# Two-layer hybrid encoder with two attentions, gated bidirectional recurrence and feed-forward

A Trainium2 kernel in Tile, and a series of changes to it. Each change is traced through the code, then its result is given.

Each of the `DEPTH = 2` layers projects a normalised input, runs two kinds of attention and a bidirectional gated recurrence (`scan_c`), and then applies an output projection and a feed-forward block. Weights and activations are split into `hi` and `lo` parts so that `mm3` forms each product from three matmuls that accumulate in PSUM. TensorE does the matmuls and transposes, ScalarE the activations and many PSUM copies, and the Vector engine and GpSimd the elementwise work, with intermediate results stored to DRAM tiles. `scan_c` carries chunk states in `st` and drives its generators `front`, `scores` and `output` by `CSEQ`; `tail` ends a layer and, in the last one, stores `out`. Tiles come from pools whose tags share a fixed number of slots, and the framework derives semaphore waits from the reads and writes of those tiles.

## The inputs

The reference program's inputs, by name, type and shape:

~~~text
x: float32 [1, 1024, 1024]
c: float32 [1, 1024]
w_mod: float32 [2, 1024, 6144]
b_mod: float32 [2, 6144]
w_in: float32 [2, 1024, 3072]
a_qk_norm: float32 [2, 2, 64]
diff_lambda: float32 [2, 4, 32]
diff_subln: float32 [2, 64]
hgrn_lower_bounds: float32 [2, 256]
hgrn_norm: float32 [2, 64]
w_out: float32 [2, 1024, 1024]
w_ff1: float32 [2, 1024, 4096]
w_ff2: float32 [2, 4096, 1024]
final_norm: float32 [1024]
~~~

## The kernel

This version passes the check below. Parts that the changes do not touch are left out, as marked.

~~~python
import math
from contextlib import ExitStack
import numpy as np
import concourse.bass as bass
import concourse.tile as tile
from concourse import mybir
from concourse._compat import with_exitstack
F32 = mybir.dt.float32
F32R = mybir.dt.float32r
I32 = mybir.dt.int32
AF = mybir.ActivationFunctionType
ALU = mybir.AluOpType
AX = mybir.AxisListType
PSUM = bass.MemoryType.PSUM
DRAM = bass.MemoryType.DRAM
P = 128
D = 1024
S = 1024
KT = D // P
HALF = 512
NFF = 4 * D // P
DEPTH = 2
EPS = 1e-6
FORGET_FLOOR = 1e-6
TINY = 1e-37
CH = 128
NCH = S // CH
LEVELS = (128, 64, 32, 16)
MID = 8
QSCALE = 2.0 ** -24
CSEQ = "fofsffosffsf"
NIN = 3
MB = 3
WAT = 4
LH = 8
OPRE = (3, 4, 5)
DEFER = (True, False)
MODAUX = 0
MACT = ()
OPN = (((0, 3, 6), False, (1, 3, 5)), ((), False, ()))
TAILW = 256
LAG = 99
NEARLY = 2
FINPE = ()
ONPE = ()
LOPOOL = ((), ())
NIP = ()
ZB = 0
FORD = "xawn"
HP = {"C": 1000, "in": 1000, "post": 1000, "start": 3000}
ORDER = """b0 m lm v0 m B00 v1 bk1 m bq1 m bk2 B10 bq2 B20 lb m ff m fb m ci ak aq0 aq1
aq2 m cq0 cg0 cq1 cg1 C A00 A10 A20 A01 A11 A21 B01 B21 B11"""
RAWA = 1
BPOOL = ((1, 1, 1), (1, 1, 1))
MWB = 2
STB = 2
QSTB, KSTB, PB, PTB, T2B, WB, NB, RAWF, WFB = 4, 2, 3, 6, 6, 3, 3, 2, 4
NLEV = len(LEVELS)
SWAP16 = [(i + 16) % 32 for i in range(32)]
T_AQ, T_AK, T_BQ, T_BK, T_CQ, T_CG = 0, 3, 4, 7, 10, 12
# ... lines 61 to 75 left out
def halves(L):
    u = np.arange(CH)
    first = u % L < L // 2
    return u[first], u[~first]
# ... lines 80 to 135 left out
def tile_hybrid_encoder(ctx: ExitStack, tc: tile.TileContext, I, out, depth=DEPTH, dbg=None):
    nc = tc.nc
    dma = nc.sync.dma_start
    from contextlib import nullcontext
    def hp(k):
        return tc.high_priority(offset=HP[k]) if k in HP else nullcontext()
    nc.scalar.preload_act_table_set("natural_log_exp_and_others")
    dram = ctx.enter_context(tc.tile_pool(name="dram", bufs=1, space=DRAM))
    const = ctx.enter_context(tc.tile_pool(name="const", bufs=1, side="left"))
    psmm = ctx.enter_context(tc.tile_pool(name="psmm", bufs=2, space=PSUM))
    psS = ctx.enter_context(tc.tile_pool(name="psS", bufs=2, space=PSUM))
    psx = ctx.enter_context(tc.tile_pool(name="psx", bufs=2, space=PSUM))
    def mmt():
        return psmm.tile([P, HALF], F32, name="mm", tag="mm")
    def auxt():
        return psx.tile([P, HALF], F32, name="aux", tag="aux")
    def big():
        return psS.tile([P, S], F32, name="S", tag="S")
    cst = const.tile([P, 3, P], F32, name="cst")
    ident, ones, bones = cst[:, 0, :], cst[:, 1, :], cst[:, 2, :]
    sel = const.tile([8, 4, P], F32, name="sel")
    fing = const.tile([P, KT], F32, name="fing")
    modc = [const.tile([P, 48], F32, name=f"modc{l}") for l in range(depth)]
    def load_constants():
        dma(modc[0], I["b_mod"][0])
        dma(sel, I["sel"])
        dma(fing, I["fin"])
        for l in range(1, depth):
            dma(modc[l], I["b_mod"][l])
    def sigmoid_parts(pool, z, n, tag, bufs=None):
        a = pool.tile([P, n], F32, name="sg_a", tag=tag, bufs=bufs)
        nc.scalar.activation(a, z, AF.Abs)
        nc.scalar.activation(a, a, AF.Exp, scale=-1.0)
        nc.scalar.activation(a, a, AF.Ln, bias=1.0)
        nc.vector.scalar_tensor_tensor(a, z, 0.0, a, op0=ALU.min, op1=ALU.subtract)
        return a
    cond = const.tile([P, KT], F32, name="cond")
    cin = const.tile([P, KT], F32, name="cin")
# ... lines 174 to 178 left out
    def modulation(l, pool, pieces, on_act):
        for pc_ in pieces:
            acc = pool.tile([P, HALF], F32, name="macc", tag="macc", bufs=1)
            for kt in range(KT):
                w = pool.tile([P, HALF], F32, name="mw", tag="mw", bufs=MWB)
# ... lines 184 to 196 left out
            if not DEFER[l]:
                modulation_sums()
    def modulation_sums():
        while mod_pending:
            l, pc_, acc = mod_pending.pop(0)
            with hp("mod"):
                ps = (mmt, auxt)[MODAUX]()
                for j in range(4):
                    nc.tensor.matmul(ps[:, j:j + 1], acc[:, j * P:(j + 1) * P], ones[:, 0:1], start=True, stop=True)
            m = modc[l][:, pc_ * 4:pc_ * 4 + 4]
            nc.vector.tensor_add(m, m, ps[:, 0:4])
            if pc_ // 2 in (1, 4):
                nc.vector.tensor_scalar_add(m, m, 1.0)
    mod_pending = []
    def modulation_start(l, pool, hook):
        cw = pool.tile([P, KT, 32], F32, name="cw", tag="cw", bufs=1)
# ... lines 213 to 215 left out
        for j in range(KT):
            w = pool.tile([P, KT, 2 * P], F32, name="mw8", tag="mw8", bufs=MB)
# ... lines 218 to 223 left out
            rows = pool.tile([P, 2 * P], F32, name="mrow", tag="mrow", bufs=2)
            nc.scalar.copy(rows, ps[:, 0:2 * P])
            pt = auxt()
            for i in range(2):
                nc.tensor.matmul(pt[:, i:i + 1], rows[:, i * P:(i + 1) * P], ones[:, 0:1], start=True, stop=True)
            m = m2[:, :, j:j + 1]
            nc.vector.tensor_add(m, m, pt[:, 0:2].unsqueeze(2))
            yield j
    raw_bufs = [2]
    lo_eng = [nc.vector]
    def wunit(pool, src):
        if isinstance(pool, list):
            pool.append(pool.pop(0))
            pool = pool[-1]
        raw = pool.tile([P, D], F32, name="w_raw", tag="w_raw", bufs=raw_bufs[0])
        dma(raw, src)
        hi = pool.tile([P, D], F32R, name="w_hi", tag="w_hi")
        nc.scalar.copy(hi, raw)
        lo = pool.tile([P, D], F32R, name="w_lo", tag="w_lo")
        lo_eng[0].tensor_sub(lo, raw, hi.bitcast(F32))
        return hi, lo
    def mm3(ps, wh, wl, ah, al, first, last):
        nc.tensor.matmul(ps, wh, ah, start=first, stop=False)
        nc.tensor.matmul(ps, wh, al, start=False, stop=False)
        nc.tensor.matmul(ps, wl, ah, start=False, stop=last)
    def split(dst_hi, dst_lo, src, eng=None):
        nc.scalar.copy(dst_hi, src)
        (eng or nc.gpsimd).tensor_sub(dst_lo, src, dst_hi.bitcast(F32))
    def rstd_tile(ps, scale, m, y, t, eng, eps=EPS):
        nc.vector.tensor_scalar(m, ps, -0.5 * scale, -0.5 * eps, op0=ALU.mult, op1=ALU.add)
        nc.scalar.activation(y, m, AF.Ln, scale=-2.0)
        nc.scalar.activation(y, y, AF.Exp, scale=-0.5)
        nc.scalar.activation(t, y, AF.Square)
        eng.tensor_mul(t, t, m)
        nc.vector.scalar_tensor_tensor(y, t, 1.5, y, op0=ALU.add, op1=ALU.mult)
        return y
    def norm_tiles(pool):
        return (pool.tile([P, HALF], F32, name="n_acc", tag="n2"), pool.tile([P, HALF], F32, name="n_y", tag="n_y", bufs=1),
                pool.tile([P, HALF], F32, name="n_t2", tag="n2"))
    def norm_stats(pool, xh, pst, sqtag="n2", on_pe=False, cs=slice(0, HALF), tiles=None, pooladd=()):
        if tiles is None:
            acc = pool.tile([P, HALF], F32, name="n_acc", tag="n2")
        else:
            acc, y, t = tiles
        acc, ps = acc[:, cs], pst()[:, cs]
        for j in range(KT):
            sq = acc
            if j > 0:
                sq = pool.tile([P, HALF], F32, name="n_sq", tag=sqtag, bufs=2 if sqtag == "ffr" else None)[:, cs]
            nc.scalar.activation(sq, xh[j][:, cs], AF.Square)
            if on_pe:
                nc.tensor.matmul(ps, ones, sq, start=j == 0, stop=j == KT - 1)
            elif j > 0:
                (nc.gpsimd if j in pooladd else nc.vector).tensor_add(acc, acc, sq)
        if not on_pe:
            nc.tensor.matmul(ps, ones, acc, start=True, stop=True)
        if tiles is None:
            y = pool.tile([P, HALF], F32, name="n_y", tag="n_y", bufs=1)
            t = pool.tile([P, HALF], F32, name="n_t2", tag="n2")
        return rstd_tile(ps, 1.0 / D, acc, y[:, cs], t[:, cs], nc.vector)
    def norm_out(hpool):
        return [hpool.tile([P, KT, HALF], F32R, name=n, tag="h") for n in ("h_hi", "h_lo")]
    def norm_apply(pool, hpool, xh, y, l, which, inplace, onpool=(), cs=slice(0, HALF), dst=None):
        sh, sc = modc[l][:, 24 * which:24 * which + 8], modc[l][:, 24 * which + 8:24 * which + 16]
        hi, lo = dst or norm_out(hpool)
        for j in range(KT):
            x, h, o = xh[j][:, cs], hi[:, j, cs], lo[:, j, cs]
            t = x if inplace else pool.tile([P, HALF], F32, name="n_t", tag="n2")[:, cs]
            c, b = sc[:, j:j + 1], sh[:, j:j + 1]
            nc.vector.scalar_tensor_tensor(t, x, c, y, op0=ALU.mult, op1=ALU.mult)
            nc.scalar.activation(h, t, AF.Identity, bias=b)
            if j in onpool:
                nc.scalar.activation(t, t, AF.Identity, bias=b)
                nc.gpsimd.tensor_sub(o, t, h.bitcast(F32))
            else:
                nc.vector.scalar_tensor_tensor(o, t, b, h.bitcast(F32), op0=ALU.add, op1=ALU.subtract)
        return hi, lo
    def norm_mod(pool, hpool, xh, l, which, pst, inplace, onpool=(), on_pe=False, pooladd=()):
        return norm_apply(pool, hpool, xh, norm_stats(pool, xh, pst, on_pe=on_pe, pooladd=pooladd), l, which, inplace, onpool)
    def dt_(name, shape):
        return dram.tile(shape, F32, name=name)
# ... lines 305 to 321 left out
    def proj_feat(h, wts):
        ps = mmt()
        hi, lo = h
        for kt in range(KT):
            wh, wl = wts[0][:, kt * P:(kt + 1) * P], wts[1][:, kt * P:(kt + 1) * P]
            mm3(ps, wh, wl, hi[:, kt, :], lo[:, kt, :], kt == 0, kt == KT - 1)
        return ps
    def proj_tok(hT, units, t0):
        ps = mmt()
        hi, lo = hT[t0 // 4]
        for tt in range(t0, t0 + 2):
            ts = slice((tt % 4) * P, (tt % 4 + 1) * P)
            o = ps[:, (tt - t0) * 256:(tt - t0 + 1) * 256]
            for kt in range(KT):
                uh, ul = units[kt // 4]
                ws = slice((kt % 4) * 256, (kt % 4 + 1) * 256)
                nc.tensor.matmul(o, hi[:, kt, ts], uh[:, ws], start=kt == 0, stop=False)
                nc.tensor.matmul(o, hi[:, kt, ts], ul[:, ws], start=False, stop=False)
                nc.tensor.matmul(o, lo[:, kt, ts], uh[:, ws], start=False, stop=kt == KT - 1)
        return ps
    def rope_store(tp, z, sh, cosT, sinT, hs, dst):
        nc.vector.stream_shuffle(sh, z, SWAP16)
        nc.gpsimd.tensor_mul(sh, sh, sinT[:, hs])
        nc.gpsimd.tensor_mul(z, z, cosT[:, hs])
        nc.gpsimd.tensor_add(z, z, sh)
        hi = tp.tile([P, HALF], F32R, name="r_hi", tag="thi", bufs=2)
        lo = tp.tile([P, HALF], F32R, name="r_lo", tag="tlo", bufs=2)
        split(hi, lo, z)
        dma(dst[0, :, hs], hi.bitcast(F32))
        dma(dst[1, :, hs], lo.bitcast(F32))
    def a_post(tp, pt, ps, gcol, cosT, sinT, half, dst):
        hs = slice(half * HALF, (half + 1) * HALF)
        z = tp.tile([P, HALF], F32, name="z", tag="t2")
        nc.scalar.copy(z, ps)
        sq = tp.tile([P, HALF], F32, name="zsq", tag="t2")
        nc.scalar.activation(sq, z, AF.Square)
        mp = mmt()
        nc.tensor.matmul(mp, bones, sq, start=True, stop=True)
        y = tp.tile([P, HALF], F32, name="zy", tag="t2")
        t = tp.tile([P, HALF], F32, name="zt", tag="t2")
        rstd_tile(mp, 1.0 / 64, sq, y, t, nc.vector)
        nc.vector.scalar_tensor_tensor(z, z, gcol, y, op0=ALU.mult, op1=ALU.mult)
        rope_store(tp, z, t, cosT, sinT, hs, dst)
    def b_post(tp, zp, ps, scale, cosT, sinT, half, dst):
        hs = slice(half * HALF, (half + 1) * HALF)
        z = zp.tile([P, HALF], F32, name="z", tag="t2")
        nc.scalar.activation(z, ps, AF.Copy, scale=scale)
        t = tp.tile([P, HALF], F32, name="zt", tag="t2")
        rope_store(tp, z, t, cosT, sinT, hs, dst)
    def v_post(tp, ps, tt, heads, s):
        hd = tp.tile([P, 4, 2, 64], F32, name="v_st", tag="st", bufs=STB)
        nc.scalar.copy(hd.rearrange("p h t c -> p t h c"), ps.rearrange("p (t h c) -> p t h c", t=2, h=4))
        for k, h in enumerate(heads):
            dma(s.v[h][:, tt:tt + 2, :], hd[:, k])
    def sm_scores(qs, ks, sl):
        sp = big()
        for hh in range(2):
            for i, q in enumerate(qs):
                nc.tensor.matmul(sp[:, hh * HALF:(hh + 1) * HALF], q[:, sl], ks[:, hh * HALF:(hh + 1) * HALF],
                                 start=i == 0, stop=i == len(qs) - 1)
        return sp
    def sm_exp(ap, sp, nm, z):
        nc.vector.tensor_reduce(nm, sp, axis=AX.X, op=ALU.max, negate=True)
        p = ap["P"].tile([P, S], F32, name="pr", tag="pr")
        nc.scalar.activation(p, sp, AF.Exp, bias=nm, accum_out=z)
        return p
    def token_rows(ap, rr, func, scale, bank):
        nc.tensor.transpose(bank[0:8, 0:P], rr, ident)
        rt = ap["tp"].tile([8, P], F32, name="rt", tag="rt", bufs=1)
        nc.scalar.activation(rt, bank[0:8, 0:P], func, scale=scale)
        return rt
    def transpose_out(p, pt, qb, engines):
        for g in range(2):
            tp = auxt()
            for j in range(4):
                kt = g * 4 + j
                nc.tensor.transpose(tp[:, j * P:(j + 1) * P], p[:, kt * P:(kt + 1) * P], ident)
            engines[g](pt[g][:, :, qb * P:(qb + 1) * P], tp.rearrange("p (j q) -> p j q", j=4))
    def pv(vt, pts, o, hp):
        ps = auxt()
        for kt in range(KT):
            for c in range(2):
                nc.tensor.matmul(ps[64 * c:64 * c + 64, 0:256], vt[:, kt, :], pts[c][kt // 4][:, kt % 4, :],
                                 start=kt == 0, stop=kt == KT - 1)
        nc.scalar.copy(o[64 * hp:64 * hp + 64, 0:256], ps[0:64, 0:256])
        nc.vector.tensor_copy(o[64 * hp:64 * hp + 64, 256:512], ps[64:128, 0:256])
    def load_v(ap, s, h):
        vt = ap["V"].tile([P, KT, 64], F32, name="vt", tag="vt")
        dma(vt, s.v[h])
        return vt
    def o_store(tp, o, cs, l, row, hq):
        n = 256
        hi = tp.tile([P, n], F32R, name="o_hi", tag="ahi", bufs=1)
        lo = tp.tile([P, n], F32R, name="o_lo", tag="alo", bufs=1)
        split(hi, lo, o[:, cs])
        ds = slice(hq * HALF + cs.start, hq * HALF + cs.stop)
        dma(scr[l].o[row][0, :, ds], hi.bitcast(F32))
        dma(scr[l].o[row][1, :, ds], lo.bitcast(F32))
    def pt_tiles(ap):
        return [ap["PT"].tile([P, 4, 256], F32, name="pt", tag="pt", bufs=PTB) for _ in range(2)]
    def attention_a(ap, l, heads, hq):
        s = scr[l]
        hs = slice(hq * HALF, (hq + 1) * HALF)
        for h in heads:
            g = h // 3
            if ap.get("ag") != (g, hq):
                ap["ag"] = (g, hq)
                ks = ap["kst"].tile([P, S], F32R, name="ks", tag="kst")
# ... lines 430 to 433 left out
            if h % 2 == 0:
                ap["o"] = ap["O"].tile([P, HALF], F32, name="o", tag="o")
                ap["rr"] = ap["sm"].tile([P, 8], F32, name="rr", tag="rr", bufs=2)
# ... lines 437 to 439 left out
            for i in range(2):
                q = ap["qst"].tile([P, HALF], F32R, name="qs", tag="qst")
# ... lines 442 to 445 left out
            for qp in range(2):
                pts.append(pt_tiles(ap))
                for qb in range(2):
                    b = 2 * qp + qb
                    c = (h % 2) * 4 + b
                    col = ap["sm"].tile([P, 4], F32, name="col", tag="col")
# ... lines 452 to 466 left out
    def attention_b(ap, l, lamc, subg, heads, hq):
        s = scr[l]
        hs = slice(hq * HALF, (hq + 1) * HALF)
        for h in heads:
            if h % 2 == 0:
                ap["o"] = ap["O"].tile([P, HALF], F32, name="o", tag="o")
                ap["rr"] = ap["sm"].tile([P, 8], F32, name="rr", tag="rr", bufs=2)
# ... lines 474 to 476 left out
            for c in range(2):
                r0 = ((2 * h + c) % 4) * 32
                ks = ap["kst"].tile([P, S], F32R, name="ks", tag="kst")
                qs = ap["qst"].tile([P, HALF], F32R, name="qs", tag="qst")
# ... lines 481 to 487 left out
            for qp in range(2):
                pts.append(pt_tiles(ap))
                for qb in range(2):
# ... lines 491 to 493 left out
                    col = ap["sm"].tile([P, 4], F32, name="col", tag="col")
# ... lines 495 to 511 left out
            if h % 2 == 1:
                tp = ap["tp"]
                rt = token_rows(ap, rr, AF.Square, math.sqrt(64 * EPS), auxt())
                for q in range(2):
                    cs = slice(q * 256, q * 256 + 256)
                    sq, y, t = [tp.tile([P, 256], F32, name="oq", tag="at1", bufs=3) for _ in range(3)]
# ... lines 518 to 526 left out
    def silu_store(tp, ps, half, dst, scale):
        hs = slice(half * HALF, (half + 1) * HALF)
        z = tp.tile([P, HALF], F32, name="z", tag="t2")
        nc.scalar.copy(z, ps)
        a = sigmoid_parts(tp, z, HALF, "t2")
        nc.scalar.activation(a, a, AF.Exp)
        nc.vector.scalar_tensor_tensor(z, z, scale, a, op0=ALU.mult, op1=ALU.mult)
        dma(dst[:, hs], z)
    def gates_store(tp, ps, tt, d, s, lb, lolb):
        n = HALF
        z = tp.tile([P, n], F32, name="z", tag="t2")
        nc.scalar.copy(z, ps)
        a = sigmoid_parts(tp, z, n, "t2")
        def two(t):
            return t.rearrange("p (t c) -> p t c", t=2)
        def bc(t):
            return t.unsqueeze(1).to_broadcast([P, 2, 256])
# ... lines 544 to 549 left out
        for i, t in enumerate((a, z)):
            st = tp.tile([P, 2, 2, 2, P], F32R, name="g_st", tag="st", bufs=STB)
            src = t.rearrange("p (t r c) -> p t r c", t=2, r=2)
            split(st[:, :, :, 0, :], st[:, :, :, 1, :], src)
            for pr in range(2):
                dma(s.lf[pr][tt:tt + 2, :, d, 2 * i:2 * i + 2, :].rearrange("t p k c -> p t k c"),
                    st.bitcast(F32)[:, :, pr, :, :])
    def scan_c(cf, cp, l, hgain, fronts_done):
        s = scr[l]
        NC = I["scm"].shape[2]
        NK = I["sck"].shape[2]
        LB = 64 * NLEV
        def rounded(name, src, n):
            t = cf.tile([P, 2, n], F32R, name=name, tag=name, bufs=1)
            for d in range(2):
                ld = cf.tile([P, n], F32, name="c_ld", tag="lf2")
                dma(ld, src[d])
                nc.vector.tensor_copy(t[:, d, :], ld)
            return t
        scm = rounded("scm", I["scm"], NC)
        sck = rounded("sck", I["sck"], NK)
        sct = rounded("sct", I["sct"], P)
        idr = sck[:, 0, NK - P:]
        onr = cf.tile([P, 2], F32R, name="onr", tag="onr", bufs=1)
        nc.vector.tensor_copy(onr, ones[:, 0:2])
        scl = cp.tile([P, NLEV + 2, P], I32, name="scl", tag="scl", bufs=1)
        dma(scl, I["scl"])
        st = cp.tile([P, 2, 2, NCH, P], F32, name="st", tag="st", bufs=1)
        nc.gpsimd.memset(st.rearrange("p a b c e -> p (a b c e)"), 0.0)
        dg = cp.tile([P, 2, 2, P], F32, name="dg", tag="dg", bufs=1)
        nc.gpsimd.memset(dg.rearrange("p a b t -> p (a b t)"), 0.0)
        for i in range(NCH - 1):
            ch = (i, NCH - 1 - i)
            lf = cf.tile([P, 2, 2, 4, P], F32R, name="lf1", tag="lf2")
            vv = cp.tile([P, 2, 2, P], F32, name="vv1", tag="vp2")
            for d in range(2):
                for pr in range(2):
                    dma(lf.bitcast(F32)[:, d, pr, :, :], s.lf[pr][ch[d], :, d, :, :])
                dma(vv[:, d, :, :], s.cv[ch[d]].rearrange("p (a b) -> p a b", a=2))
            es = mmt()
            tot = mmt()
            for d in range(2):
                o = es[:, d * 256:(d + 1) * 256]
                for k in range(4):
                    nc.tensor.matmul(o, sct[:, d, :] if k < 2 else idr, lf[:, d, :, k, :], start=k == 0, stop=k == 3)
            for d in range(2):
                for pr in range(2):
                    for hl in range(2):
                        nc.tensor.matmul(tot[:, (2 * d + pr) * 2:(2 * d + pr) * 2 + 2], lf[:, d, pr, hl, :], onr,
                                         start=hl == 0, stop=hl == 1)
            ex = cf.tile([P, 2, 2, P], F32, name="ex1", tag="ex1", bufs=2)
            nc.scalar.activation(ex.rearrange("p a b c -> p (a b c)"), es, AF.Exp)
            lam = cf.tile([P, 8], F32, name="lam1", tag="lam1")
            nc.scalar.activation(lam, tot[:, 0:8], AF.Exp)
            up = mmt()
            for d in range(2):
                for pr in range(2):
                    nc.tensor.matmul(up[:, (2 * d + pr) * P:(2 * d + pr + 1) * P], ex[:, d, pr, :], vv[:, d, pr, :],
                                     start=True, stop=True)
            for d in range(2):
                nx = ch[d] + 1 if d == 0 else ch[d] - 1
                for pr in range(2):
                    for b in range(2):
                        bs = slice(64 * b, 64 * b + 64)
                        u = up[bs, (2 * d + pr) * P + 64 * b:(2 * d + pr) * P + 64 * b + 64]
                        nc.vector.scalar_tensor_tensor(
                            st[bs, d, pr, nx, bs], st[bs, d, pr, ch[d], bs], lam[bs, (2 * d + pr) * 2:(2 * d + pr) * 2 + 1],
                            u, op0=ALU.mult, op1=ALU.add)
        NT = 2 * CH
        eng = nc.gpsimd
        def front(pr, c0, res):
            tsl = slice(c0 * CH, c0 * CH + NT)
            lf = cf.tile([P, 2, 2, 4, P], F32R, name="lf2", tag="lf2")
            dma(lf.bitcast(F32).rearrange("p c d h n -> p c (d h n)"),
                s.lf[pr][c0:c0 + 2].rearrange("c p d h n -> p c (d h n)"))
            vp = cp.tile([P, 2, 2, P], F32, name="vp2", tag="vp2")
            nc.gpsimd.memset(vp[:, :, 0, 64:128], 0.0)
            nc.gpsimd.memset(vp[:, :, 1, 0:64], 0.0)
            for h in range(2):
                dma(vp[:, :, h, 64 * h:64 * h + 64],
                    s.cv[c0:c0 + 2, :, pr * P + 64 * h:pr * P + 64 * h + 64].rearrange("c p e -> p c e"))
            qt = cf.tile([P, NT], F32, name="q2", tag="q2")
            dma(qt, s.cq[pr][:, tsl])
            gt = cp.tile([P, NT], F32, name="g2", tag="g2")
            dma(gt, s.cg[pr][:, tsl])
            K = cp.tile([P, NLEV, NT], F32, name="K", tag="K")
            Q = cp.tile([P, NLEV, 2, 2, 64], F32, name="Q", tag="Q")
            Km = cp.tile([P, 2, NT], F32, name="Km", tag="Km")
            Qm = cp.tile([P, 2, 2, NT], F32, name="Qm", tag="Qm")
            for d in range(2):
                for c in range(2):
                    cs = slice(c * CH, (c + 1) * CH)
                    ek = mmt()
                    for k in range(4):
                        m = scm[:, d, 0:NK] if k < 2 else sck[:, d, :]
                        nc.tensor.matmul(ek[:, 0:NK], lf[:, c, d, k, :], m, start=k == 0, stop=k == 3)
                    for i in range(NLEV):
                        hf = LEVELS[i] // 2
                        nc.scalar.activation(K[:, i, cs].rearrange("p (b x l) -> p x b l", x=2, l=hf)[:, d],
                                             ek[:, i * 64:(i + 1) * 64].rearrange("p (b l) -> p b l", l=hf), AF.Exp)
                    nc.scalar.activation(Km[:, d, cs], ek[:, LB:NK], AF.Exp)
                    if c == 1:
                        yield
                    eq = mmt()
                    for k in range(2):
                        nc.tensor.matmul(eq, lf[:, c, d, k, :], scm[:, d, NK:NC], start=k == 0, stop=k == 1)
                    nc.scalar.activation(Q[:, :, 1 - d, c, :], eq[:, 0:LB].rearrange("p (i u) -> p i u", i=NLEV), AF.Exp)
                    nc.scalar.activation(Qm[:, d, :, cs], eq[:, LB:].rearrange("p (k u) -> p k u", k=2), AF.Exp)
                    if c == 0 or d == 1:
                        yield
            for d in range(2):
                eng.tensor_mul(Qm[:, d], Qm[:, d], qt.unsqueeze(1).to_broadcast([P, 2, NT]))
            for i in range(NLEV):
                q = Q[:, i].rearrange("p x c u -> p x (c u)").rearrange("p x (b l) -> p x b l", l=LEVELS[i] // 2)
                eng.tensor_mul(q, q, qt.rearrange("p (b x l) -> p x b l", x=2, l=LEVELS[i] // 2))
            res += [pr, c0, tsl, vp, gt, K, Q, Km, Qm]
            yield
        def scores(res):
            pr, c0, tsl, vp, gt, K, Q, Km, Qm = res
            A = cp.tile([P, 2, 2, P], F32, name="A", tag="A")
            def score(pairs):
                sp = [mmt(), mmt()]
                for i, (k, q) in enumerate(pairs):
                    for c in range(2):
                        for h in range(2):
                            hs = slice(64 * h, 64 * h + 64)
                            o = (2 * i + c) * P
                            nc.tensor.matmul(sp[h][:, o:o + P], k(hs, c), q(hs, c), start=True, stop=True)
                return [t.rearrange("p (i c t) -> p i c t", i=2, c=2) for t in sp]
            def natural(t, i):
                hf = LEVELS[i] // 2
                return lambda hs, c: t[hs, i, :, c, :].rearrange("p x (b l) -> p b x l", l=hf)
            def mid(t):
                return lambda hs, c: t[hs, c * CH:(c + 1) * CH]
            def bc(i):
                return scl[:, i, :].unsqueeze(1).to_broadcast([P, 2, P])
            sp = score([(mid(Km[:, d, :]), mid(Qm[:, d, 0, :])) for d in range(2)])
            for h in range(2):
                nc.scalar.copy(A[:, h], sp[h][:, 0])
                nc.vector.copy_predicated(A[:, h], bc(NLEV), sp[h][:, 1])
                nc.vector.copy_predicated(dg[:, h], bc(NLEV + 1), sp[h][:, 1])
            yield
            for i in range(0, NLEV, 2):
                sp = score([(mid(K[:, j, :]), natural(Q, j)) for j in (i, i + 1)])
                for j in range(2):
                    for h in range(2):
                        nc.vector.copy_predicated(A[:, h], bc(i + j), sp[h][:, j])
                if i == 0:
                    yield
            eng.tensor_add(A, A, dg)
            res.append(A)
            yield
        def output(res):
            pr, c0, tsl, vp, gt, K, Q, Km, Qm, A = res
            op = mmt()
            for c in range(2):
                cs = slice(c * CH, (c + 1) * CH)
                for h in range(2):
                    nc.tensor.matmul(op[:, cs], vp[:, c, h, :], A[:, h, c, :], start=h == 0, stop=False)
                for d in range(2):
                    nc.tensor.matmul(op[:, cs], st[:, d, pr, c0 + c, :], Qm[:, d, 1, cs], start=False, stop=d == 1)
            o = cp.tile([P, NT], F32, name="o2", tag="o2")
            nc.scalar.activation(o, op[:, 0:NT], AF.Copy, scale=1.0 / QSCALE)
            yield
            sq = cp.tile([P, NT], F32, name="sq2", tag="t1", bufs=4)
            nc.scalar.activation(sq, o, AF.Square)
            mp = mmt()
            nc.tensor.matmul(mp[:, 0:NT], bones, sq, start=True, stop=True)
            y = cp.tile([P, NT], F32, name="y2", tag="t1", bufs=4)
            t = cp.tile([P, NT], F32, name="t2c", tag="t1", bufs=4)
            rstd_tile(mp[:, 0:NT], 1.0 / 64, sq, y, t, eng)
            nc.vector.scalar_tensor_tensor(o, o, hgain, y, op0=ALU.mult, op1=ALU.mult)
            eng.tensor_mul(o, o, gt)
            hi = cp.tile([P, NT], F32R, name="o_hi", tag="ohi", bufs=1)
            lo = cp.tile([P, NT], F32R, name="o_lo", tag="olo", bufs=1)
            split(hi, lo, o)
            dma(s.o[6 + pr][0, :, tsl], hi.bitcast(F32))
            dma(s.o[6 + pr][1, :, tsl], lo.bitcast(F32))
            yield
        units = [(pr, 2 * q4) for q4 in range(NCH // 2) for pr in range(2)]
        res = {}
        run = {}
        for n in range(len(units) + 2):
            if n < len(units):
                res[n] = []
                run["f"] = front(*units[n], res[n])
            if 0 <= n - 1 < len(units):
                run["s"] = scores(res[n - 1])
            if 0 <= n - 2 < len(units):
                run["o"] = output(res[n - 2])
            for k in CSEQ:
                if k in run:
                    next(run[k], None)
            if n == len(units) - 1:
                fronts_done()
    SIDES = ("left", "right")
    def open_pools(specs):
        c = ExitStack()
        return c, {n: c.enter_context(tc.tile_pool(name=nm, bufs=b, side=sd)) for n, nm, b, sd in specs}
    def load_x(pool, l, half, tag="x"):
        xh = []
        for j in range(KT):
            x = pool.tile([P, HALF], F32, name="x", tag=tag)
            dma(x, I["xT"][j * P:(j + 1) * P, half * HALF:(half + 1) * HALF] if l == 0 else scr[l].x[j][half])
            xh.append(x)
        return xh
    def input_pools(l, side):
        return open_pools([("tp", f"t_in{l}", T2B, side), ("w", f"w_in{l}", WB, side)])
# ... lines 758 to 762 left out
    def hook(j):
        if j == WAT:
            ready.extend(wunit(first_in[1]["w"], I["w_feat"][0, t]) for t in (T_BK, T_BQ))
# ... lines 766 to 783 left out
    for l in range(depth):
        s = scr[l]
        A, B = SIDES[l % 2], SIDES[1 - l % 2]
# ... lines 787 to 795 left out
        pc = pp.tile([P, 4], F32, name=f"pc{l}")
# ... lines 797 to 799 left out
        lam2 = pp.tile([P, 3], F32, name=f"lam2_{l}")
        lb = tp.tile([P, 256], F32, name="lb", tag="lb", bufs=1)
        lolb = tp.tile([P, 256], F32, name="lolb", tag="lolb", bufs=1)
        def lambda_column():
            lp = tp.tile([P, 4, 32], F32, name="lp", tag="t2")
            dma(lp.rearrange("p a b -> p (a b)"), I["lam"][l].partition_broadcast(P))
            pr_ = tp.tile([P, 2, 32], F32, name="pr_", tag="t2")
            for i in range(2):
                nc.vector.tensor_mul(pr_[:, i, :], lp[:, 2 * i, :], lp[:, 2 * i + 1, :])
            nc.vector.reduce_sum(lam2[:, 0:2], pr_, axis=AX.X)
            nc.scalar.activation(lam2[:, 0:2], lam2[:, 0:2], AF.Exp)
            nc.vector.tensor_sub(lam2[:, 2:3], lam2[:, 0:1], lam2[:, 1:2])
            nc.vector.tensor_scalar(lam2[:, 2:3], lam2[:, 2:3], lam_init, -1.0, op0=ALU.add, op1=ALU.mult)
        def lower_bounds():
            lbt = tp.tile([P, DEPTH, 256], F32, name="lbt", tag="t2")
# ... lines 815 to 832 left out
        def feat_tiles(jobs):
            with hp('in'):
                feat_tiles_(jobs)
        def tok_group(g, post):
            with hp('in'):
                tok_group_(g, post)
        def feat_tiles_(jobs):
            ws = [ready.pop(0) if ready else wunit(wp, I["w_feat"][l, j[0]]) for j in jobs]
            for half in range(2):
                for w, j in zip(ws, jobs):
                    ps = proj_feat(hT[half], w)
                    with hp('post'):
                        j[1](ps, half)
        def tok_group_(g, post):
            units = [wunit(wp, I["w_tok"][l, g, i]) for i in range(2)]
            for tt in range(0, NCH, 2):
                ps = proj_tok(hT, units, tt)
                with hp('post'):
                    post(ps, tt)
        def tables(i):
            c = tp.tile([P, S], F32, name="cosT", tag="tab", bufs=2)
            dma(c, I["rope"][i])
            sn = tp.tile([P, S], F32, name="sinT", tag="tab", bufs=2)
            dma(sn, I["rope"][i + 1])
            return c, sn
        def ci_post(ps, tt):
            z = tp.tile([P, HALF], F32, name="z", tag="t2")
            nc.scalar.copy(z, ps)
            dma(s.cv[tt:tt + 2].rearrange("t p c -> p t c"), z.rearrange("p (t c) -> p t c", t=2))
# ... lines 862 to 865 left out
        def mod_some(n):
            modulation_sums()
            modulation(0, tp, mp[0][:n], bool(mp[0]) and mp[0][0] in MACT)
            mp[0] = mp[0][n:]
        tab = {}
        def table(i):
            if i not in tab:
                tab[i] = tables(i)
            return tab[i]
        def rope_b(k, dst, sc):
            t = table(2)
            return (k, lambda ps, half: b_post(tp, tp, ps, sc, t[0], t[1], half, dst))
        def rope_a(k, dst, g):
            t = table(0)
            return (k, lambda ps, half: a_post(tp, ap["PT"], ps, pc[:, g:g + 1], t[0], t[1], half, dst))
        jobs = {
            "v0": lambda: tok_group(G_V0, lambda ps, tt: v_post(tp, ps, tt, (0, 1, 2, 3), s)),
            "v1": lambda: tok_group(G_V1, lambda ps, tt: v_post(tp, ps, tt, (4, 5, 6, 7), s)),
            "ff": lambda: tok_group(G_FF, lambda ps, tt: gates_store(tp, ps, tt, 0, s, lb, lolb)),
            "fb": lambda: tok_group(G_FB, lambda ps, tt: gates_store(tp, ps, tt, 1, s, lb, lolb)),
            "ci": lambda: tok_group(G_CI, ci_post),
            "m": lambda: mod_some(1),
            "lm": lambda_column,
            "lb": lower_bounds,
            "ak": lambda: feat_tiles([rope_a(T_AK, s.ak, 1)]),
            "b0": lambda: feat_tiles([rope_b(T_BK, s.bk[0], 1.0), rope_b(T_BQ, s.bq[0], qsc)]),
            "cq0": lambda: feat_tiles([jc(T_CQ, s.cq[0], 0.125 * QSCALE)]),
            "cq1": lambda: feat_tiles([jc(T_CQ + 1, s.cq[1], 0.125 * QSCALE)]),
# ... lines 894 to 900 left out
        def attend(tok):
            k, pr, hq = tok[0], int(tok[1]), int(tok[2])
            with hp("att"):
                if k == "A":
                    attention_a(ap, l, (2 * pr, 2 * pr + 1), hq)
                else:
                    ap["ag"] = None
                    attention_b(ap, l, lamc, subg, (2 * pr, 2 * pr + 1), hq)
        def load_o(half, pool, rows, oT=None):
            if oT is None:
                oT = [pool.tile([P, KT, HALF], F32R, name="oT", tag="h") for _ in range(2)]
            for j in rows:
                for i in range(2):
                    dma(oT[i].bitcast(F32)[:, j, :], s.o[j][i, :, half * HALF:(half + 1) * HALF])
            return oT
        for tok in ORDER.split():
            if tok == "C":
                modulation_sums()
                wctx.close()
                hctx.close()
                octx, o_ = open_pools([("h", f"o{l}", 2, A)])
# ... lines 922 to 924 left out
                def early_weights():
                    cctx.close()
                    raw_bufs[0] = 1
                    lo_eng[0] = nc.gpsimd
                    wctx, w_ = open_pools([("w", f"w0_{l}", WFB // 2, A)])
                    return wctx, w_["w"], [wunit(w_["w"], I["w_out"][l, j]) for j in range(NEARLY)]
                early = []
                with hp("C"):
                    scan_c(c_["c"], b_["c"], l, pc[:, 3:4], lambda: early.append(early_weights()))
                bctx.close()
# ... lines 935 to 944 left out
        G = 2
        NG = NFF // G
# ... lines 947 to 958 left out
        def w1_units(g):
            return [wunit(wp, I["w_ff1"][l, g * G + i]) for i in range(G)]
        def w2_units(g):
            return [wunit(wp, I["w_ff2"][l, (g * G + i) * P:(g * G + i + 1) * P, :]) for i in range(G)]
        def ff1(h, w1):
            outs = []
            for i in range(G):
                ps = proj_feat(h, w1[i])
                a = act.tile([P, 2, HALF], F32R, name="act", tag="act")
                r = npool.tile([P, HALF], F32, name="ff_r", tag="ffr", bufs=2)
# ... lines 969 to 973 left out
            return outs
        def ff2(xh, w2, acts, wide, c0=0, n=HALF):
            cs = slice(c0, c0 + n)
            for j in range(KT):
# ... lines 978 to 989 left out
                elif j % 2 == 1:
                    for k in range(2):
                        x = xh[j - 1 + k][:, cs]
                        nc.vector.scalar_tensor_tensor(x, sp[:, k * HALF:k * HALF + n], g2[:, j - 1 + k:j + k], x,
                                                       op0=ALU.mult, op1=ALU.add)
        def ffn_half(xh, h, groups, wide, finish=None):
            groups = list(groups)
            if not groups:
# ... lines 998 to 1009 left out
        def ffn_both(xa, ha, xb, hb, groups, hook):
# ... lines 1011 to 1027 left out
            ff2(xb, *prev, True)
            tiles = norm_tiles(npool)
            if not last:
                nxt.append(norm_out(h_["h"]))
            ffn_half(xb, hb, range(LH), True, lambda cs: tail(1, xb, cs, tiles))
        nxt = []
        def tail(half, xh, cs=slice(0, HALF), tiles=None):
            ts = slice(half * HALF + cs.start, half * HALF + cs.stop)
            if dbg is not None and l == 0:
                for j in range(KT):
                    dma(dbg["x2"][j * P:(j + 1) * P, ts], xh[j][:, cs])
            if not last:
                for j in range(KT):
                    dma(scr[l + 1].x[j][half][:, cs], xh[j][:, cs])
            y = norm_stats(npool, xh, auxt, "ffr", half in (FINPE if last else ONPE), cs, tiles)
            if not last:
                dst = nxt[half] if half < len(nxt) else None
                r = norm_apply(npool, h_["h"], xh, y, l + 1, 0, half not in NIP, LOPOOL[half], cs, dst)
                if dst is None:
                    nxt.append(r)
                return
            for j in range(KT):
                x = xh[j][:, cs]
                if j % 3 == 2:
                    nc.scalar.activation(x, x, AF.Copy, scale=fing[:, j:j + 1])
                    nc.gpsimd.tensor_mul(x, x, y)
                else:
                    nc.vector.scalar_tensor_tensor(x, x, fing[:, j:j + 1], y, op0=ALU.mult, op1=ALU.mult)
                dma(out[j * P:(j + 1) * P, ts], x)
        def hook(g):
            modulation_sums()
            if l + 1 < depth and 0 <= g - LH < 6:
                modulation(l + 1, mpool, (2 * (g - LH), 2 * (g - LH) + 1), False)
        x0, h0 = out_proj(0, f_["x"], o_["h"], heads0, [j for j in range(KT) if j not in OPRE])
        ffn_half(x0, h0, range(LH - 1), False)
        actx.close()
# ... lines 1064 to 1075 left out
def lay_out(inputs):
    a = {k: np.asarray(v) for k, v in inputs.items()}
    def feat(w):
        k, n = w.shape
        return w.reshape(k // P, P, n // P, P).transpose(2, 1, 0, 3).reshape(n // P, P, k)
    def tok(w):
        return w.reshape(2, 4, P, 256).transpose(0, 2, 1, 3).reshape(2, P, 1024)
# ... lines 1083 to 1101 left out
    o["gains"] = np.stack([np.stack([np.tile(qk[l, 0], 2), np.tile(qk[l, 1], 2), np.tile(a["diff_subln"][l], 2),
                                     np.tile(a["hgrn_norm"][l], 2)], 1) for l in range(DEPTH)])
# ... lines 1104 to 1108 left out
def kernel(**inputs):
# ... lines 1110 to 1114 left out
    for name, arr in data.items():
        aps[name] = nc.dram_tensor(f"in_{name}", arr.shape, mybir.dt.from_np(arr.dtype), kind="ExternalInput").ap()
    out = nc.dram_tensor("out_0_dram", (D, S), F32, kind="ExternalOutput").ap()
# ... lines 1118 to 1123 left out
~~~

## The check

Each version is built for the chip and then run in the instruction-level simulator with its race detector on. The run must end, and the outputs must be finite and agree with the reference within bounds. A version can fail by a data race (a PSUM bank conflict among them), a semaphore race, a deadlock, NaN or inf, wrong values, a read of memory that it has not written, or a refusal by the build. The simulator fills memory that was never written with NaN and refuses most reads of bytes that still belong to an earlier tile. Tile gives a tile its slot at its first write; tiles of one tag take their slots in the order in which the code first writes them, while other ready work may be reordered; a deadlock over slots is found when the kernel is built.

## Change 1, to the kernel above

~~~diff
--- before.py
+++ after.py
@@ -240,7 +240,7 @@
         hi = pool.tile([P, D], F32R, name="w_hi", tag="w_hi")
         nc.scalar.copy(hi, raw)
         lo = pool.tile([P, D], F32R, name="w_lo", tag="w_lo")
-        lo_eng[0].tensor_sub(lo, raw, hi.bitcast(F32))
+        nc.gpsimd.tensor_sub(lo, raw, hi.bitcast(F32))
         return hi, lo
     def mm3(ps, wh, wl, ah, al, first, last):
         nc.tensor.matmul(ps, wh, ah, start=first, stop=False)
@@ -290,6 +290,11 @@
             x, h, o = xh[j][:, cs], hi[:, j, cs], lo[:, j, cs]
             t = x if inplace else pool.tile([P, HALF], F32, name="n_t", tag="n2")[:, cs]
             c, b = sc[:, j:j + 1], sh[:, j:j + 1]
+            if y is None:
+                nc.scalar.activation(h, t, AF.Identity, scale=c, bias=b)
+                nc.vector.tensor_scalar(t, t, c, b, op0=ALU.mult, op1=ALU.add)
+                (nc.vector if j % 2 else nc.gpsimd).tensor_sub(o, t, h.bitcast(F32))
+                continue
             nc.vector.scalar_tensor_tensor(t, x, c, y, op0=ALU.mult, op1=ALU.mult)
             nc.scalar.activation(h, t, AF.Identity, bias=b)
             if j in onpool:
~~~

`wunit` now always computes `lo` with `nc.gpsimd.tensor_sub` rather than with `lo_eng[0]`, and `norm_apply` gains a branch taken when `y is None`. Two things are to be checked: whether each `w_lo` tile is complete before any `mm3` reads it and before its `w_raw` slot is refilled, and whether every caller of `norm_apply` gets the normalisation it needs from the branch its `y` selects.

`wunit` fills `raw` by `dma`, ScalarE writes `hi`, and GpSimd reads both and writes `lo`; all three are SBUF tiles, which GpSimd can reach. `mm3` reads `lo` as `wl` in its third matmul. That is a tracked read after write, so TensorE waits for the subtraction's semaphore, and the Trainium skill's "GPSIMD Engine Reference" says an instruction completes only when all eight cores are done and the data has landed. A `w_raw` slot, one of `raw_bufs[0]`, is released after both its readers, the copy and the subtraction, so the next `dma` waits for GpSimd.

`norm_mod` and `tail` hand `norm_apply` what `norm_stats` returns, which is the `y` tile that `rstd_tile` returns. In the kernel above every call feeds `y` as a tensor to `nc.vector.scalar_tensor_tensor(t, x, c, y, ...)`, which None cannot be, and the diff alters no caller. `y is None` is evaluated while the kernel is built and is false, so the `KT` = 8 turns emit the same normalisation instructions.

Verdict: it passes the check.

Result: the version passed the check.

## Change 2, to the kernel above

This one passes the check and is taken as given; a later change starts from it.

~~~diff
--- before.py
+++ after.py
@@ -29,6 +29,8 @@
 MID = 8
 QSCALE = 2.0 ** -24
 CSEQ = "fofsffosffsf"
+SSEQ = "s s f0 s f0 f0 s f0 f0 f0 f1 s f1 f1 c0 s f1 f1 c0 s f1 f1 c0"
+LFB = 4
 NIN = 3
 MB = 3
 WAT = 4
@@ -562,7 +564,7 @@
         def rounded(name, src, n):
             t = cf.tile([P, 2, n], F32R, name=name, tag=name, bufs=1)
             for d in range(2):
-                ld = cf.tile([P, n], F32, name="c_ld", tag="lf2")
+                ld = cf.tile([P, n], F32, name="c_ld", tag="lf2", bufs=LFB)
                 dma(ld, src[d])
                 nc.vector.tensor_copy(t[:, d, :], ld)
             return t
@@ -578,24 +580,24 @@
         nc.gpsimd.memset(st.rearrange("p a b c e -> p (a b c e)"), 0.0)
         dg = cp.tile([P, 2, 2, P], F32, name="dg", tag="dg", bufs=1)
         nc.gpsimd.memset(dg.rearrange("p a b t -> p (a b t)"), 0.0)
-        for i in range(NCH - 1):
+        def state(i):
             ch = (i, NCH - 1 - i)
-            lf = cf.tile([P, 2, 2, 4, P], F32R, name="lf1", tag="lf2")
-            vv = cp.tile([P, 2, 2, P], F32, name="vv1", tag="vp2")
+            lf = [cf.tile([P, 2, 4, P], F32R, name="lf1", tag="lf2", bufs=LFB) for _ in range(2)]
+            vv = cp.tile([P, 2, 2, P], F32, name="vv1", tag="vv1")
             for d in range(2):
                 for pr in range(2):
-                    dma(lf.bitcast(F32)[:, d, pr, :, :], s.lf[pr][ch[d], :, d, :, :])
+                    dma(lf[d].bitcast(F32)[:, pr, :, :], s.lf[pr][ch[d], :, d, :, :])
                 dma(vv[:, d, :, :], s.cv[ch[d]].rearrange("p (a b) -> p a b", a=2))
             es = mmt()
             tot = mmt()
             for d in range(2):
                 o = es[:, d * 256:(d + 1) * 256]
                 for k in range(4):
-                    nc.tensor.matmul(o, sct[:, d, :] if k < 2 else idr, lf[:, d, :, k, :], start=k == 0, stop=k == 3)
+                    nc.tensor.matmul(o, sct[:, d, :] if k < 2 else idr, lf[d][:, :, k, :], start=k == 0, stop=k == 3)
             for d in range(2):
                 for pr in range(2):
                     for hl in range(2):
-                        nc.tensor.matmul(tot[:, (2 * d + pr) * 2:(2 * d + pr) * 2 + 2], lf[:, d, pr, hl, :], onr,
+                        nc.tensor.matmul(tot[:, (2 * d + pr) * 2:(2 * d + pr) * 2 + 2], lf[d][:, pr, hl, :], onr,
                                          start=hl == 0, stop=hl == 1)
             ex = cf.tile([P, 2, 2, P], F32, name="ex1", tag="ex1", bufs=2)
             nc.scalar.activation(ex.rearrange("p a b c -> p (a b c)"), es, AF.Exp)
@@ -619,9 +621,10 @@
         eng = nc.gpsimd
         def front(pr, c0, res):
             tsl = slice(c0 * CH, c0 * CH + NT)
-            lf = cf.tile([P, 2, 2, 4, P], F32R, name="lf2", tag="lf2")
-            dma(lf.bitcast(F32).rearrange("p c d h n -> p c (d h n)"),
-                s.lf[pr][c0:c0 + 2].rearrange("c p d h n -> p c (d h n)"))
+            lf = [cf.tile([P, 2, 4, P], F32R, name="lf2", tag="lf2", bufs=LFB) for _ in range(2)]
+            for d in range(2):
+                dma(lf[d].bitcast(F32).rearrange("p c h n -> p c (h n)"),
+                    s.lf[pr][c0:c0 + 2, :, d].rearrange("c p h n -> p c (h n)"))
             vp = cp.tile([P, 2, 2, P], F32, name="vp2", tag="vp2")
             nc.gpsimd.memset(vp[:, :, 0, 64:128], 0.0)
             nc.gpsimd.memset(vp[:, :, 1, 0:64], 0.0)
@@ -642,7 +645,7 @@
                     ek = mmt()
                     for k in range(4):
                         m = scm[:, d, 0:NK] if k < 2 else sck[:, d, :]
-                        nc.tensor.matmul(ek[:, 0:NK], lf[:, c, d, k, :], m, start=k == 0, stop=k == 3)
+                        nc.tensor.matmul(ek[:, 0:NK], lf[d][:, c, k, :], m, start=k == 0, stop=k == 3)
                     for i in range(NLEV):
                         hf = LEVELS[i] // 2
                         nc.scalar.activation(K[:, i, cs].rearrange("p (b x l) -> p x b l", x=2, l=hf)[:, d],
@@ -652,7 +655,7 @@
                         yield
                     eq = mmt()
                     for k in range(2):
-                        nc.tensor.matmul(eq, lf[:, c, d, k, :], scm[:, d, NK:NC], start=k == 0, stop=k == 1)
+                        nc.tensor.matmul(eq, lf[d][:, c, k, :], scm[:, d, NK:NC], start=k == 0, stop=k == 1)
                     nc.scalar.activation(Q[:, :, 1 - d, c, :], eq[:, 0:LB].rearrange("p (i u) -> p i u", i=NLEV), AF.Exp)
                     nc.scalar.activation(Qm[:, d, :, cs], eq[:, LB:].rearrange("p (k u) -> p k u", k=2), AF.Exp)
                     if c == 0 or d == 1:
@@ -727,14 +730,22 @@
             dma(s.o[6 + pr][1, :, tsl], lo.bitcast(F32))
             yield
         units = [(pr, 2 * q4) for q4 in range(NCH // 2) for pr in range(2)]
-        res = {}
+        res = {n: [] for n in range(len(units))}
+        fronts = [front(*units[n], res[n]) for n in range(len(units))]
+        both = [scores(res[n]) for n in range(len(units))]
         run = {}
+        step = 0
+        for k in SSEQ.split():
+            if k == "s":
+                state(step)
+                step += 1
+            else:
+                next((fronts if k[0] == "f" else both)[int(k[1])], None)
         for n in range(len(units) + 2):
             if n < len(units):
-                res[n] = []
-                run["f"] = front(*units[n], res[n])
+                run["f"] = fronts[n]
             if 0 <= n - 1 < len(units):
-                run["s"] = scores(res[n - 1])
+                run["s"] = both[n - 1]
             if 0 <= n - 2 < len(units):
                 run["o"] = output(res[n - 2])
             for k in CSEQ:
~~~

## Change 3, to the kernel above

This one passes the check and is taken as given; a later change starts from it.

~~~diff
--- before.py
+++ after.py
@@ -1039,13 +1039,21 @@
             if not last:
                 for j in range(KT):
                     dma(scr[l + 1].x[j][half][:, cs], xh[j][:, cs])
-            y = norm_stats(npool, xh, auxt, "ffr", half in (FINPE if last else ONPE), cs, tiles)
-            if not last:
+            with hp("tail") if cs.start > 0 else nullcontext():
+                y = norm_stats(npool, xh, auxt, "ffr", half in (FINPE if last else ONPE), cs, tiles)
+            if last:
+                waiting.append((xh, y, cs, ts))
+                if cs.stop == HALF:
+                    for w in reversed(waiting):
+                        store_out(*w)
+                    waiting.clear()
+            else:
                 dst = nxt[half] if half < len(nxt) else None
                 r = norm_apply(npool, h_["h"], xh, y, l + 1, 0, half not in NIP, LOPOOL[half], cs, dst)
                 if dst is None:
                     nxt.append(r)
-                return
+        waiting = []
+        def store_out(xh, y, cs, ts):
             for j in range(KT):
                 x = xh[j][:, cs]
                 if j % 3 == 2:
~~~

## Change 4, on top of change 3

~~~diff
--- before.py
+++ after.py
@@ -47,7 +47,7 @@
 NIP = ()
 ZB = 0
 FORD = "xawn"
-HP = {"C": 1000, "in": 1000, "post": 1000, "start": 3000}
+HP = {"C": 1000, "in": 1000, "post": 1000, "start": 3000, "tail": 1000}
 ORDER = """b0 m lm v0 m B00 v1 bk1 m bq1 m bk2 B10 bq2 B20 lb m ff m fb m ci ak aq0 aq1
 aq2 m cq0 cg0 cq1 cg1 C A00 A10 A20 A01 A11 A21 B01 B21 B11"""
 RAWA = 1
~~~

A `"tail"` entry of 1000 is added to `HP`, so `norm_stats` on slices with `cs.start > 0` is scheduled at raised priority. Two things are to be checked: whether the raised squares of `xh` still follow the `ff2` updates of the same columns, and whether the `ffr` and `aux` slots they take can always be released by work that does not wait on them.

`ff2` updates `x = xh[j - 1 + k][:, cs]` in place on the Vector engine, and `norm_stats` reads `xh[j][:, cs]` with `AF.Square` on ScalarE. The two name the same tile, so the square carries a read-after-write edge and is not ready before the update. `tc.high_priority(offset=1000)` only ranks ready instructions and removes no edge. The later overwrite of `x` in `store_out` keeps its edge behind the square as well.

`ffr` has 2 slots and the `aux` pool has 2. Tiles of one tag are first written in code order at any priority, so a raised `sq` cannot pass an earlier `ff_r`, nor a raised bank an earlier `aux` tile. `FINPE` and `ONPE` are empty and `pooladd` is `()`, so each of the seven `sq` tiles (j = 1 to 7) is freed by `tensor_add(acc, acc, sq)` on the Vector engine, which takes no new slot. The `aux` bank is written from `acc` and freed by the first line of `rstd_tile`, which writes into `m`, again `acc`. Neither release takes a slot of its own, so these two tags can form no circle.

Verdict: it passes the check.

Result: the version passed the check.

## Change 5, to the kernel above

~~~diff
--- before.py
+++ after.py
@@ -343,7 +343,7 @@
         nc.vector.stream_shuffle(sh, z, SWAP16)
         nc.gpsimd.tensor_mul(sh, sh, sinT[:, hs])
         nc.gpsimd.tensor_mul(z, z, cosT[:, hs])
-        nc.gpsimd.tensor_add(z, z, sh)
+        nc.vector.tensor_add(z, z, sh)
         hi = tp.tile([P, HALF], F32R, name="r_hi", tag="thi", bufs=2)
         lo = tp.tile([P, HALF], F32R, name="r_lo", tag="tlo", bufs=2)
         split(hi, lo, z)
~~~

In `rope_store` the addition of `sh` into `z` moves from GpSimd to the Vector engine. Two things are to be checked: whether the addition waits for both GpSimd multiplies that write `sh` and `z`, and whether `split` reads `z` only after the Vector engine has written it.

`nc.vector.stream_shuffle(sh, z, SWAP16)` writes `sh`; GpSimd then multiplies `sh` by `sinT[:, hs]` and `z` by `cosT[:, hs]`, both in place. The addition reads those two tiles on another engine, so it has one read-after-write edge on each multiply, and the framework makes the Vector engine wait for the semaphore ticks of GpSimd that cover both. `z` and `sh` are whole `[P, HALF]` tiles that start at partition 0. The two SBUF inputs thus start in one quadrant, and the hang that the Trainium skill's "VectorE: DVE Perf Modes" describes for inputs starting in different quadrants cannot begin at this addition.

`split(hi, lo, z)` first runs `nc.scalar.copy(hi, z)` and then a GpSimd `tensor_sub` that reads `z` and `hi`. Both read the tile that the Vector engine writes in place, so both wait for the addition, and the subtraction also waits for the copy. The sum is the same fp32 addition of the same operands. The move creates no tile and takes no slot, and the two `dma` calls still read `hi` and `lo` after their writers.

Verdict: it passes the check.

Result: the version passed the check.

## Change 6, on top of change 2

~~~diff
--- before.py
+++ after.py
@@ -730,22 +730,14 @@
             dma(s.o[6 + pr][1, :, tsl], lo.bitcast(F32))
             yield
         units = [(pr, 2 * q4) for q4 in range(NCH // 2) for pr in range(2)]
-        res = {n: [] for n in range(len(units))}
-        fronts = [front(*units[n], res[n]) for n in range(len(units))]
-        both = [scores(res[n]) for n in range(len(units))]
+        res = {}
         run = {}
-        step = 0
-        for k in SSEQ.split():
-            if k == "s":
-                state(step)
-                step += 1
-            else:
-                next((fronts if k[0] == "f" else both)[int(k[1])], None)
         for n in range(len(units) + 2):
             if n < len(units):
-                run["f"] = fronts[n]
+                res[n] = []
+                run["f"] = front(*units[n], res[n])
             if 0 <= n - 1 < len(units):
-                run["s"] = both[n - 1]
+                run["s"] = scores(res[n - 1])
             if 0 <= n - 2 < len(units):
                 run["o"] = output(res[n - 2])
             for k in CSEQ:
~~~

The `SSEQ` driver and the prebuilt `fronts` and `both` lists are removed, and the main loop again creates `front` and `scores` generators as it reaches each unit. Two things are to be checked: whether `state` runs for all seven steps before `output` reads `st`, and whether each `res[n]` is filled by its `front` before `scores` unpacks it.

In the version it starts from, `state(step)` is called only by the loop over `SSEQ.split()`, once for each of its seven `s` tokens. The diff deletes that loop and leaves `def state(i):` without a call anywhere in `scan_c`. `st` therefore has one writer left, the `nc.gpsimd.memset` to 0.0; the `scalar_tensor_tensor` that fills `st[bs, d, pr, nx, bs]` sits inside `state`. `output` still multiplies `st[:, d, pr, c0 + c, :]` by `Qm[:, d, 1, cs]` and adds the product. Zero is the right state only for chunk 0 with d = 0 and chunk 7 with d = 1, so 14 of the 16 pairs of direction and chunk lose everything carried from other chunks.

`front` has six yields and appends nine entries before the sixth, while `CSEQ` holds seven `f`. Unit n is therefore filled in iteration n, and `scores(res[n - 1])` unpacks one iteration later. Its three yields match three `s`, so `A` is present for `output`. This order holds.

Nothing blocks and every read is of written memory, so the run ends with finite values, but `s.o[6 + pr]` lacks the recurrence between chunks and the result is wrong.

Verdict: it gives wrong values.

Result: the version gave wrong values.

~~~text
output 0 (1, 1024, 1024): relative error 3.001e-02 (under 2e-2 is asked for); farthest at (0, 935, 350): -3.9938247203826904 for -8.565751075744629
~~~
